# A change to a kernel

A Trainium2 kernel in Tile. Each change is traced through the code before it is run; then its result is given, and at the end why.

## The inputs

From the reference program:

~~~python
D_MODEL = 2048
BATCH = 1
SEQ = 1024
DEPTH = 1
GRID_W = 64
PLE_DIM = 256
D_ATTN = 1024
N_HEADS = 8
N_KV_HEADS = 2
HEAD_DIM = D_ATTN // N_HEADS
ROPE_THETA = 10000.0
Q_BLOCK = 128
D_SSM = 1024
SSM_GROUP = 16
N_SSM_GROUPS = D_SSM // SSM_GROUP
SSM_STATE = 64
DT_MIN = 0.001
DT_MAX = 0.1
D_MIX = D_ATTN + D_SSM
D_KV = N_KV_HEADS * HEAD_DIM
IN_SPLITS = (D_ATTN, D_KV, D_KV, D_ATTN, D_SSM, D_SSM)
D_IN = sum(IN_SPLITS)
EPS = 1e-6
kernel_name = "hybrid_gqa_axialrope_bis5_block"
~~~

The reference program's inputs, by name, type and shape:

~~~text
x: float32 [1, 1024, 2048]
p: float32 [1, 1, 1024, 256]
norm_mix: float32 [1, 2048]
w_in: float32 [1, 2048, 4608]
q_norm: float32 [1, 128]
k_norm: float32 [1, 128]
ssm_a_re: float32 [1, 2, 64, 64]
ssm_a_im: float32 [1, 2, 64, 64]
ssm_log_dt: float32 [1, 2, 64]
ssm_b_re: float32 [1, 2, 64, 64, 16]
ssm_b_im: float32 [1, 2, 64, 64, 16]
ssm_c_re: float32 [1, 2, 64, 16, 64]
ssm_c_im: float32 [1, 2, 64, 16, 64]
ssm_d: float32 [1, 1024]
w_glu: float32 [1, 1024, 2048]
b_glu: float32 [1, 2048]
w_out: float32 [1, 2048, 2048]
norm_ple: float32 [1, 2048]
w_ple_gate: float32 [1, 2048, 2048]
w_ple_proj: float32 [1, 256, 2048]
norm_final: float32 [2048]
~~~

## The kernel

This version passes the check below. Parts that the changes do not touch are left out, as marked.

~~~python
import math
from contextlib import ExitStack
import concourse.bass as bass
import concourse.tile as tile
from concourse import mybir
from concourse.masks import make_identity
from concourse._compat import with_exitstack
F32 = mybir.dt.float32
F32R = mybir.dt.float32r
I32 = mybir.dt.int32
ALU = mybir.AluOpType
AF = mybir.ActivationFunctionType
AX = mybir.AxisListType
SEQ = 1024
# ... lines 15 to 42 left out
def ssm_params(nc, pool, are, aim, ldt, sgn, prm_a, prm_b):
# ... lines 44 to 50 left out
    def tt(a, b, op, out=None, eng=nc.vector):
        out = new() if out is None else out
        ops.append(lambda: eng.tensor_tensor(g(out), g(a), g(b), op))
# ... lines 54 to 56 left out
    def ts(a, s1, op0, s2=None, op1=None, out=None):
        out = new() if out is None else out
        if s2 is None:
            ops.append(lambda: nc.vector.tensor_scalar(g(out), g(a), s1, None, op0))
        else:
            ops.append(lambda: nc.vector.tensor_scalar(g(out), g(a), s1, s2, op0, op1))
        return out
    def stt(a, s, b, op0, op1, out=None):
        out = new() if out is None else out
        ops.append(lambda: nc.vector.scalar_tensor_tensor(g(out), g(a), s, g(b), op0, op1))
# ... lines 67 to 74 left out
    def pow2(n):
        t = ts(n, 127.0, ALU.add, 8388608.0, ALU.mult)
        i = new(I32)
        ops.append(lambda: nc.vector.tensor_copy(g(i), g(t)))
# ... lines 79 to 98 left out
    def copy(out, a, eng=nc.vector):
        ops.append(lambda: eng.tensor_copy(g(out), g(a)))
    def power(re, im, k, rot):
        pl = nc.gpsimd
        n = 1 << k
        if k == 0:
            ops.append(lambda: pl.memset(prm_a[:, :, re], 1.0))
            ops.append(lambda: pl.memset(prm_a[:, :, im], 0.0))
# ... lines 107 to 113 left out
        by = [Lazy(lambda i=i: g(rot[:, i])[:, :, None].to_broadcast(sh)) for i in range(2)]
# ... lines 115 to 132 left out
    half = ts(k, 0.5, ALU.mult)
    d = tt(half, rnd(half), ALU.subtract)
# ... lines 135 to 144 left out
    for _ in range(3):
# ... lines 146 to 160 left out
    ops.append(lambda: pl.tensor_scalar(prm_a[:, :, P_G : P_G + 8], prm_a[:, :, P_G + 16 : P_G + 24], -1.0, None, ALU.mult))
# ... lines 162 to 167 left out
    ops.append(lambda: nc.vector.reciprocal(g(rden), g(den)))
# ... lines 169 to 174 left out
    ops.append("table a")
    e0 = pair()
    ops.append(lambda: nc.vector.memset(g(e0[:, 0]), 1.0))
    ops.append(lambda: nc.vector.memset(g(e0[:, 1]), 0.0))
# ... lines 179 to 190 left out
    for a, b in ((P_E + 16, P_E), (P_W, P_W + 16), (P_W + 8, P_W + 8)):
        ops.append(lambda a=a, b=b: nc.vector.tensor_scalar(
            prm_b.get()[:, :, b : b + 8], prm_b.get()[:, :, a : a + 8], -1.0, None, ALU.mult))
    ops.append("table b")
    return ops
class Kernel:
# ... lines 197 to 203 left out
    W_DMA, W_SPLIT = 4, 2
    SSM_PERIOD = 13
    def __init__(self, ctx, tc, ins, out):
        self.tc, self.nc, self.ctx = tc, tc.nc, ctx
        self.i, self.out = ins, out
        def pool(name, **kw):
            return ctx.enter_context(tc.tile_pool(name=name, **kw))
        self.const = pool("const", bufs=1)
        self.big = pool("big", bufs=self.NBIG)
        self.wp = pool("wp", bufs=4)
        self.sm = pool("sm", bufs=1)
        self.ps = pool("ps", bufs=1, space=bass.MemoryType.PSUM)
# ... lines 216 to 218 left out
    def bg(self, gen):
        self.bgs.append(gen)
    def tick(self):
        self.nt += 1
        for g in list(self.bgs):
            try:
                next(g)
            except StopIteration:
                self.bgs.remove(g)
        if self.fq and self.fq[0][0] <= self.nt and (not self.paced or self.nt % 5 != 4):
            self.fill(*self.fq.pop(0)[1:])
# ... lines 230 to 241 left out
        return self.ps.tile([128, SEQ], F32, name=name, tag="A", bufs=2)
    def psC(self, name, shape=(128, 512)):
        return self.ps.tile(list(shape), F32, name=name, tag="C", bufs=4)
    @staticmethod
    def half(h):
        return slice(512 * h, 512 * h + 512)
    def split(self, H, L, src, scale=None):
        nc = self.nc
        if scale is None:
            nc.scalar.copy(H, src)
            nc.vector.tensor_tensor(L, src, H.bitcast(F32), ALU.subtract)
        else:
            nc.scalar.activation(H, src, AF.Copy, scale=scale)
            nc.vector.scalar_tensor_tensor(L, src, scale, H.bitcast(F32), ALU.mult, ALU.subtract)
    def split_pool(self, H, L, src):
        nc = self.nc
        nc.gpsimd.tensor_copy(H, src)
        nc.gpsimd.tensor_tensor(L, src, H.bitcast(F32), ALU.subtract)
# ... lines 260 to 291 left out
    def w_plan(self):
        q = []
        def tile_(w, nk):
            q.extend((w[:, 128 * j : 128 * min(j + 4, nk)], min(4, nk - j)) for j in range(0, nk, 4))
        w_in = self.i["w_in"]
        first = self.order[:2]
        for j in range(4):
            for kind, n in first:
                q.append((w_in[self.COL[kind] + n, :, self.half(j)], 4))
        for kind, n in self.order[2:]:
            tile_(w_in[self.COL[kind] + n], KD)
        self.w_end = len(q)
        for _ in range(2):
# ... lines 305 to 310 left out
    def w_dma(self):
        src, k = self.wq[len(self.w_raw)]
        raw = self.wp.tile([128, 512], F32, name="wraw", tag="wraw", bufs=3)
        self.nc.sync.dma_start(raw[:, : k * 128], src)
        self.w_raw.append(raw)
    def w_split(self):
        n = len(self.w_hl)
        k = self.wq[n][1]
        H = self.wp.tile([128, 4, 128], F32R, name="wH", tag="wH", bufs=4)
        L = self.wp.tile([128, 4, 128], F32R, name="wL", tag="wL", bufs=4)
        self.split(H[:, :k], L[:, :k], self.w_raw[n].rearrange("p (k m) -> p k m", m=128)[:, :k])
        self.w_raw[n] = None
        self.w_hl.append((H, L))
    def w_next(self):
        n = self.wi
        while len(self.w_raw) < min(n + self.W_DMA + 1, self.w_end):
# ... lines 327 to 329 left out
        while len(self.w_hl) < min(n + self.W_SPLIT + 1, self.w_end):
# ... lines 331 to 335 left out
    def sw_plan(self):
# ... lines 337 to 342 left out
        ):
            for pr in pairs:
                self.su.append([w[n][:, 128 * k : 128 * k + 512] for n in pr for k in (k0, k0 + 4)])
        self.sr, self.shl, self.sg = {}, {}, 0
    def sw_dma(self, u, blocks):
        if u < len(self.su):
            for j in blocks:
                r = self.bk.tile([128, 512], F32, name="sraw", tag="sraw", bufs=6)
# ... lines 351 to 354 left out
            self.sr[o] = self.wp.tile([128, 512], F32, name="wraw", tag="wraw", bufs=3)
        eng = self.nc.vector if 18 <= u < 23 else self.nc.gpsimd
        eng.tensor_tensor(self.sr[o], self.sr[a], self.sr[b], op)
    def sw_prep(self, g):
# ... lines 359 to 363 left out
        H = self.wp.tile([128, 4, 128], F32R, name="wH", tag="wH", bufs=4)
        L = self.wp.tile([128, 4, 128], F32R, name="wL", tag="wL", bufs=4)
        raw = self.sr[src].rearrange("p (k m) -> p k m", m=128)
        hp = self.ps.tile([128, 4, 128], F32, name="hp", tag="A", bufs=2)
        self.nc.scalar.copy(H, raw)
        self.nc.scalar.copy(hp, H.bitcast(F32))
        self.nc.vector.tensor_tensor(L, raw, hp, ALU.subtract)
        self.shl[g] = (H, L)
# ... lines 372 to 374 left out
        elif i == 1:
            self.sw_sum(u, A11, A11, A21, ALU.subtract)
            del self.sr[A21]
        elif i == 2:
            self.sw_sum(u, A12, A12, S2, ALU.subtract)
            del self.sr[S2]
        elif i == 3:
            del self.sr[A11]
            self.sw_dma(u + 1, (0, 1))
        elif i == 4:
            del self.sr[S1]
        elif i == 5:
# ... lines 387 to 390 left out
    def sw_next(self):
# ... lines 392 to 396 left out
        return self.shl.pop(g)
    def consts(self):
# ... lines 399 to 409 left out
        self.ones = c.tile([128, 128], F32, name="ones")
        nc.gpsimd.memset(self.ones, 1.0)
        self.dT = c.tile([64, NG], F32, name="dT")
        self.rope_t = c.tile([128, 2, 64], F32, name="rope_t")
        self.Bm = []
        for j in range(2):
            t = c.tile([128, 2, 2, 48], F32, name=f"Bm{j}")
            nc.gpsimd.memset(t, 0.0)
            self.Bm.append(t)
        self.rq = c.tile([128, NH * T], F32, name="rq")
        self.rqs = c.tile([128, NH * T], F32, name="rqs")
        self.rk = c.tile([128, T], F32, name="rk")
        self.ev = c.tile([128, T], F32, name="ev")
        self.xsq = c.tile([128, SEQ], F32, name="xsq")
    def scratch(self):
        def d(name, shape=(128, SEQ)):
            return self.dr.tile(list(shape), F32, name=name)
        self.d_u = [d(f"d_u{n}", (T, 128, C)) for n in range(8)]
        self.d_y = [d(f"d_y{n}", (T, 128, C)) for n in range(8)]
        self.d_ga = [d(f"d_ga{n}") for n in range(8)]
        self.d_gs = [d(f"d_gs{n}") for n in range(8)]
        self.d_q = [d(f"d_q{n}") for n in range(NH)]
        self.d_k = [d(f"d_k{n}") for n in range(NKV)]
        self.d_v = [d(f"d_v{n}") for n in range(NKV)]
        self.d_o = [d(f"d_o{n}") for n in range(NH)]
        self.d_y2 = [d(f"d_y2_{n}") for n in range(8)]
        self.d_ms = [d(f"d_ms{n}") for n in range(8)]
        self.d_p = [d(f"d_p{n}") for n in range(KD)]
        self.d_h = [d(f"d_h{n}") for n in range(KD)]
        self.d_t = [[d(f"d_t{s}_{k}", (2, 128, SEQ)) for k in range(4)] for s in range(4)]
        self.d_g = [d(f"d_g{n}") for n in range(KD)]
        self.d_pa = d("d_pa", (128, NG, NPA))
        self.d_pb = d("d_pb", (128, NG, NPB))
    def x_dma(self, k):
        if k >= KD:
            return
        xt = self.xp.tile([128, SEQ], F32, name="xraw", tag="xraw", bufs=5)
        for s in [self.half(0), self.half(1)] if k == 0 else [slice(0, SEQ)]:
            self.nc.sync.dma_start(xt[:, s], self.i["xT"][k][:, s])
        self.xraw.append(xt)
    def x_split(self, k):
        H = self.b4(f"hH{k}", dt=F32R)
        L = self.b4(f"hL{k}", dt=F32R)
        self.hH.append(H)
        self.hL.append(L)
        for s in [self.half(0), self.half(1)] if k == 0 else [slice(0, SEQ)]:
            self.split(H[:, s], L[:, s], self.xraw[k][:, s], self.g_mix[:, k : k + 1])
    def x_sq(self, k):
        nc = self.nc
        xt = self.xraw[k]
        self.xraw[k] = None
        if k == 0:
            nc.scalar.activation(self.xsq, xt, AF.Square)
            return
        sq = self.xp.tile([128, SEQ], F32, name="xq", tag="xq", bufs=2)
        nc.scalar.activation(sq, xt, AF.Square)
        nc.vector.tensor_tensor(self.xsq, self.xsq, sq, ALU.add)
    def x_rstd(self):
        self.rstd = self.xsq
        pc = self.colsum([self.xsq[:, self.half(h)] for h in range(2)])
        yield
        self.rsqrt(pc, DM, self.rk)
        self.nc.vector.tensor_scalar(self.ev, pc, EPS / DM, EPS * EPS, ALU.mult, ALU.add)
        dg = [self.spread(self.rk[:, 4 * h : 4 * h + 4]) for h in range(2)]
        for _ in range(4):
            yield
        for h in range(2):
            r = self.rows(dg[h])
            self.nc.vector.tensor_copy(self.xsq[:, self.half(h)], r)
        yield
    def mm_k(self, ps, w, kk, k):
        nc = self.nc
        H, L = w
        rH, rL = self.hH[k], self.hL[k]
        for h in range(2):
            s = self.half(h)
            nc.tensor.matmul(ps[h], H[:, kk, :], rH[:, s], start=(k == 0), stop=False)
            nc.tensor.matmul(ps[h], H[:, kk, :], rL[:, s], start=False, stop=False)
        for h in range(2):
            nc.tensor.matmul(ps[h], L[:, kk, :], rH[:, self.half(h)], start=False, stop=(k == KD - 1))
# ... lines 490 to 502 stand in the diff
        self.nc.vector.tensor_tensor(z, ps[h], self.rstd[:, self.half(h)], ALU.mult)
        return z, self.half(h)
    def fin_u(self, j, ps):
        for h in range(2):
            z, s = self.evac(ps, h)
            yield
            self.nc.sync.dma_start(
                self.d_u[j][4 * h : 4 * h + 4].rearrange("t f c -> f t c"), z.rearrange("p (t c) -> p t c", t=4)
            )
    def fin_gate(self, dst, ps):
        for h in range(2):
            z, s = self.evac(ps, h)
            self.nc.scalar.activation(z, z, AF.Silu)
            yield
            yield
            self.nc.sync.dma_start(dst[:, s], z)
    def fin_ga(self, j, ps):
        return self.fin_gate(self.d_ga[j], ps)
    def fin_gs(self, j, ps):
        return self.fin_gate(self.d_gs[j], ps)
    def fin_v(self, j, ps):
        nc = self.nc
        zs = [self.evac(ps, h) for h in range(2)]
        for _ in range(8):
            yield
        os_ = []
        for z, s in zs:
            pc = self.psC("vtr")
            for b in range(4):
                nc.tensor.transpose(pc[:, 128 * b : 128 * b + 128], z[:, 128 * b : 128 * b + 128], self.ident)
            o = self.t2k("tq")
            nc.scalar.copy(o, pc)
            os_.append((o, s))
            yield
        for o, s in os_:
            yield
            nc.sync.dma_start(self.d_v[j][:, s], o)
    def rope_ap(self, which, p, h):
        n = p.stop - p.start
        if p.start < 64:
            return self.rope_t[p, which, 0:16][:, None, :, None].to_broadcast((n, 4, 16, 8))
        a = self.rope_t[p, which, 32 * h : 32 * h + 32].rearrange("p (t j) -> p t j", t=4)
        return a[:, :, None, :].to_broadcast((n, 4, 16, 8))
    def rope(self, z, dst):
        nc = self.nc
        def v4(a):
            return a.rearrange("p (t b j) -> p t b j", t=4, j=8)
        t2 = self.t2k("t4", (128, SEQ))
        for a in range(4):
            b = a ^ 1
            nc.sync.dma_start(t2[32 * b : 32 * b + 32], z[32 * a : 32 * a + 32])
        for _ in range(4):
            yield
        for h in range(2):
            s = self.half(h)
            for p in (slice(0, 64), slice(64, 128)):
                nc.vector.tensor_tensor(v4(t2[p, s]), v4(t2[p, s]), self.rope_ap(1, p, h), ALU.mult)
                nc.vector.tensor_tensor(v4(z[p, s]), v4(z[p, s]), self.rope_ap(0, p, h), ALU.mult)
                yield
            nc.vector.tensor_tensor(z[:, s], z[:, s], t2[:, s], ALU.add)
        yield
        yield
        nc.sync.dma_start(dst, z)
    def evac_qk(self, ps, g):
        nc = self.nc
        z = self.t2k("zz", (128, SEQ))
        sq = [self.t2k("tq") for _ in range(2)]
        for h in range(2):
            nc.scalar.activation(z[:, self.half(h)], ps[h], AF.Copy, scale=g)
        for h in range(2):
            nc.scalar.activation(sq[h], ps[h], AF.Square)
        return z, sq
    def fin_q(self, j, ps):
        nc = self.nc
        z, sq = self.evac_qk(ps, self.g_q)
        yield
        yield
        thread = self.rope(z, self.d_q[j])
        for _ in range(7):
            next(thread)
            yield
        pc = self.colsum(sq)
        next(thread)
        yield
        nc.vector.tensor_copy(self.rq[:, T * j : T * j + T], pc)
        yield from thread
# ... lines 589 to 592 left out
    def fin_k(self, j, ps):
        nc = self.nc
        z, sq = self.evac_qk(ps, self.g_k)
        for _ in range(7):
# ... lines 597 to 601 left out
        for _ in range(9):
            yield
        for h in range(2):
            s = self.half(h)
# ... lines 606 to 608 left out
        yield from self.rope(z, self.d_k[j])
    def params(self, pool):
# ... lines 611 to 626 left out
        ):
            if op == "table a":
                nc.sync.dma_start(self.d_pa, prm_a)
                for _ in range(12):
                    yield
            elif op == "table b":
# ... lines 633 to 706 left out
    def ssm(self):
# ... lines 708 to 715 left out
        for _ in range(9):
            yield
        WT = self.ssm_WT(E)
        for _ in range(3):
# ... lines 720 to 725 left out
        for b in range(nb):
# ... lines 727 to 789 left out
            for _ in range(2):
# ... lines 791 to 796 left out
            for _ in range(2):
# ... lines 798 to 826 left out
    def load_split(self, name, src, raw, pool=False):
        H, L = self.b4(name + "H", dt=F32R), self.b4(name + "L", dt=F32R)
        raw = self.t2k(raw, (128, SEQ))
        self.nc.sync.dma_start(raw, src)
        yield
        for h in range(2):
            yield
            s = self.half(h)
            if pool:
                self.split_pool(H[:, s], L[:, s], raw[:, s])
            else:
                self.split(H[:, s], L[:, s], raw[:, s])
        self.att[name] = (H, L)
# ... lines 840 to 843 left out
    def attn_scores(self, b):
# ... lines 845 to 848 left out
        S = self.psA(f"S{h}_{t}")
        qs = slice(C * t, C * t + C)
        for n in range(2):
            s = self.half(n)
            nc.tensor.matmul(S[:, s], qH[:, qs], kH[:, s], start=True, stop=False)
            nc.tensor.matmul(S[:, s], qH[:, qs], kL[:, s], start=False, stop=False)
        for n in range(2):
            s = self.half(n)
# ... lines 857 to 874 left out
    def attn_tr(self, P, PT, bi):
        nc = self.nc
        for hf in range(2):
            pc = self.psC("ptr", (128, 4, 128))
            for b in range(4):
                nc.tensor.transpose(pc[:, b], P[:, 512 * hf + 128 * b : 512 * hf + 128 * b + 128], self.ident)
            H, L = PT[hf]
            o = slice(128 * bi, 128 * bi + 128)
            nc.scalar.copy(H[:, :, o], pc)
            nc.vector.tensor_tensor(L[:, :, o], pc, H[:, :, o].bitcast(F32), ALU.subtract)
    def attn_pv(self, o, PT, h, hf):
        nc = self.nc
        vH, vL = self.att[f"v{h // REP}"]
        H, L = PT[hf]
        for k in range(4):
            kt = 4 * hf + k
            ks = slice(128 * kt, 128 * kt + 128)
            nc.tensor.matmul(o, vH[:, ks], H[:, k], start=(kt == 0), stop=False)
            nc.tensor.matmul(o, vH[:, ks], L[:, k], start=False, stop=False)
            nc.tensor.matmul(o, vL[:, ks], H[:, k], start=False, stop=(kt == 7))
    def attn_first(self):
# ... lines 896 to 898 left out
        yield from self.load_split("k0", self.d_k[0], "zz")
        yield from self.load_split("q0", self.d_q[0], "t4")
        yield from self.load_split("v0", self.d_v[0], "zz")
        self.load_ga(0)
    def attn_next(self, h):
        if h % REP == 0:
            yield from self.load_split(f"k{h // REP}", self.d_k[h // REP], "zz", True)
            yield from self.load_split(f"v{h // REP}", self.d_v[h // REP], "t4", True)
        yield from self.load_split(f"q{h}", self.d_q[h], "zz" if h % 2 else "t4", True)
        self.load_ga(h)
    def attention(self):
        nc = self.nc
        NB = NH * T
        P, PT = {}, {}
        for b in range(NB + 4):
            if b < NB:
                h, t = b // T, b % T
                if t == 1 and h + 1 < NH:
                    self.bg(self.attn_next(h + 1))
                st = self.attn_scores(b)
            if 1 <= b <= NB:
                pm = P[b - 1]
                nc.vector.reciprocal(pm[1][:, 3:4], pm[1][:, 2:3])
            if b < NB:
                self.attn_max(*st)
            self.tick()
            c = b - 2
            if 0 <= c < NB:
                if c % 2 == 0:
                    PT[c // 2] = [
                        (self.b4("PTH", (128, 4, 256), F32R), self.b4("PTL", (128, 4, 256), F32R)) for _ in range(2)
                    ]
                self.attn_tr(P.pop(c)[0], PT[c // 2], c % 2)
            if 1 <= b <= NB:
                self.attn_norm(*P[b - 1])
            if b < NB:
                P[b] = self.attn_exp(*st)
            yield b
            c = b - 4
            if c >= 0:
                h, pr = c // T, (c % T) // 2
                if c % 2 == 0:
                    self.o_ps = self.psC("pv", (128, 256))
                self.attn_pv(self.o_ps, PT[c // 2], h, c % 2)
                if c % 2 == 1:
                    del PT[c // 2]
                    ga = self.att[f"ga{h}"]
                    s = slice(256 * pr, 256 * pr + 256)
                    nc.vector.tensor_tensor(ga[:, s], self.o_ps, ga[:, s], ALU.mult)
                    if pr == 3:
                        nc.sync.dma_start(self.d_o[h], ga)
            self.tick()
    def hl(self, name):
        return self.b4(name, (128, 2, 512), F32R)
    def put(self, X, key, src, gain=None, pool=False, wait=6):
        x = self.hl("st")
        self.nc.sync.dma_start(x[:, 1].bitcast(F32), src)
        self.fq.append((self.nt + wait, X, key, x, gain, pool))
    def fill(self, X, key, x, gain, pool):
        if pool:
            self.split_pool(x[:, 0], x[:, 1], x[:, 1].bitcast(F32))
        else:
            self.split(x[:, 0], x[:, 1], x[:, 1].bitcast(F32), gain)
        X[key] = (x[:, 0], x[:, 1])
    def y_prep(self, js, tiles):
# ... lines 964 to 966 left out
        for _ in range(5):
# ... lines 968 to 975 left out
    def t_make(self, s, src, four, k_wait, lag, gain=None):
        gp = self.nc.gpsimd
        for _ in range(13 if gain is not None else 0):
            yield
        def src_parts(a, n):
            return [a] if n == 1 else [a[:, self.half(0)], a[:, self.half(1)]]
        for k in range(4):
# ... lines 983 to 986 left out
            b = [x for p in two for t in p for x in ([t] if len(p) == 2 else [t[:, self.half(0)], t[:, self.half(1)]])]
            for _ in range(k_wait):
# ... lines 989 to 1002 left out
            for _ in range(lag):
# ... lines 1004 to 1007 left out
    def four_cyc(self):
        return [[self.cyc(), self.cyc()] for _ in range(2)]
# ... lines 1010 to 1028 left out
    def unit(self, X, thread, nxt, hook):
        nc = self.nc
        for i in range(7):
            H, L = self.sw_next()
            ps = self.psC("pr")
            for k in range(4):
# ... lines 1035 to 1038 left out
                nc.tensor.matmul(ps, H[:, k], x[0], start=(k == 0), stop=False)
                nc.tensor.matmul(ps, H[:, k], x[1], start=False, stop=False)
                nc.tensor.matmul(ps, L[:, k], x[0], start=False, stop=(k == 3))
                self.tick()
            thread.send(ps)
            if i == 3 and nxt is not None:
                next(nxt)
            hook(i)
    def later(self, n, *dmas):
        for _ in range(n):
# ... lines 1049 to 1051 left out
    def u_glu(self, n):
        nc = self.nc
        h0, h1 = self.half(0), self.half(1)
        bv, bg = self.b_glu[:, n : n + 1], self.b_glu[:, n + 8 : n + 9]
# ... lines 1056 to 1059 left out
        gs = self.bk.tile([128, SEQ], F32, name="cx", tag="cx", bufs=4)
        nc.sync.dma_start(gs, self.d_gs[n])
        ps = yield
        u1 = self.t2k("tz")
        nc.scalar.copy(u1, ps)
        ps = yield
# ... lines 1066 to 1068 left out
        ps = yield
        nc.vector.tensor_tensor(u1, ps, u1, ALU.add)
        ps = yield
        u2 = self.t2k("tz")
        nc.vector.tensor_tensor(u2, ps, u1, ALU.add)
        ps = yield
# ... lines 1075 to 1077 left out
        def half_1():
            yield
            nc.scalar.activation(g1, g1, AF.Sigmoid, bias=bg)
            yield
            nc.gpsimd.tensor_tensor(v(g1), v(g1), rev(gs[:, h1]), ALU.mult)
            for _ in range(5):
                yield
            nc.vector.tensor_tensor(v(gs[:, h1]), rev(u1), rev(g1), ALU.mult)
        def half_0():
            yield
            nc.scalar.activation(u2, u2, AF.Sigmoid, bias=bg)
# ... lines 1089 to 1091 left out
            for _ in range(5):
                yield
            nc.sync.dma_start(self.d_ms[n], gs)
        self.bg(half_1())
        ps = yield
        nc.vector.tensor_tensor(u1, ps, u1, ALU.add)
        ps = yield
        nc.vector.tensor_tensor(u2, ps, u2, ALU.add)
        self.bg(half_0())
        yield
    def u_out(self, m, src, dst, sq):
        nc = self.nc
        h0, h1 = self.half(0), self.half(1)
        r = []
        for j in range(2):
            t = self.bk.tile([128, SEQ], F32, name="cx", tag="cx", bufs=4)
            nc.sync.dma_start(t, src[2 * m + j])
            r.append(t)
        def add(x, h, u):
            nc.gpsimd.tensor_tensor(x[:, h], x[:, h], u, ALU.add)
        def done(x, h, ps):
            self.bg(close(x, h, ps))
        def close(x, h, ps):
            for _ in range(3):
                yield
            nc.vector.tensor_tensor(x[:, h], ps, x[:, h], ALU.add)
            if not sq:
                return
            yield
            yield
            acc = self.xsq[:, h]
            if m == 0 and x is r[0 if h is h0 else 1]:
                nc.scalar.activation(acc, x[:, h], AF.Square)
            else:
                s2 = self.t2k("tq")
                nc.scalar.activation(s2, x[:, h], AF.Square)
                yield
                nc.gpsimd.tensor_tensor(acc, acc, s2, ALU.add)
        ps = yield
        u1 = self.t2k("tz")
        nc.scalar.copy(u1, ps)
        add(r[0], h0, u1)
        ps = yield
        done(r[0], h0, ps)
        ps = yield
        nc.vector.tensor_tensor(u1, ps, u1, ALU.add)
        ps = yield
        u2 = self.t2k("tz")
        nc.vector.tensor_tensor(u2, ps, u1, ALU.add)
        add(r[1], h1, u2)
        add(r[1], h0, u2)
        ps = yield
        nc.vector.tensor_tensor(u1, ps, u1, ALU.add)
        add(r[0], h1, u1)
        done(r[1], h1, ps)
        ps = yield
        done(r[0], h1, ps)
        self.bg(self.later(8, (dst[2 * m], r[0])))
        ps = yield
        done(r[1], h0, ps)
        self.bg(self.later(8, (dst[2 * m + 1], r[1])))
        yield
    def u_gate(self, m):
        nc = self.nc
        h0, h1 = self.half(0), self.half(1)
        r = [self.bk.tile([128, SEQ], F32, name="cx", tag="cx", bufs=4) for _ in range(2)]
        ps = yield
        u1 = self.t2k("tz")
        nc.scalar.copy(u1, ps)
        ps = yield
        nc.vector.tensor_tensor(r[0][:, h0], ps, u1, ALU.add)
        ps = yield
        nc.vector.tensor_tensor(u1, ps, u1, ALU.add)
        ps = yield
        u2 = self.t2k("tz")
        nc.vector.tensor_tensor(u2, ps, u1, ALU.add)
        ps = yield
        nc.vector.tensor_tensor(u1, ps, u1, ALU.add)
        nc.vector.tensor_tensor(r[1][:, h1], ps, u2, ALU.add)
        ps = yield
        nc.vector.tensor_tensor(r[0][:, h1], ps, u1, ALU.add)
        self.bg(self.later(8, (self.d_g[2 * m], r[0])))
        ps = yield
# ... lines 1175 to 1181 stand in the diff
                H, L = self.w_next()
            while k not in xs:
                assert self.bgs or self.fq
                self.tick()
            x = xs[k]
            nc.tensor.matmul(ps, H[:, k % 4], x[0], start=(k == 0), stop=False)
            nc.tensor.matmul(ps, H[:, k % 4], x[1], start=False, stop=False)
# ... lines 1189 to 1194 stand in the diff
        pc = self.colsum([self.xsq[:, self.half(h)] for h in range(2)])
        yield
        self.rsqrt(pc, DM, self.rk[:, 0:8])
        dg = [self.spread(self.rk[:, 4 * h : 4 * h + 4]) for h in range(2)]
        for _ in range(10):
            yield
        for h in range(2):
# ... lines 1202 to 1214 stand in the diff
        if last:
# ... lines 1216 to 1222 stand in the diff
            s2 = self.t2k("tq")
            nc.scalar.activation(s2, hp, AF.Square)
            nc.gpsimd.tensor_tensor(acc, acc, s2, ALU.add)
        if hf == 1 and n % 3 == 2:
            nc.scalar.activation(hp, hp, AF.Copy, scale=self.g_fin[:, n : n + 1])
    def finish(self, hf, hs, acc):
        nc = self.nc
        if hf == 0:
            for _ in range(5):
                yield
        pc = self.colsum([acc])
        if hf == 1:
            part = self.t2k("tq", (128, 4))
            nc.vector.tensor_scalar(part, pc, 1.0, None, ALU.mult)
            pc = self.colsum([self.last_sq])
            nc.vector.tensor_tensor(part, pc, part, ALU.add)
            pc = part
        yield
        yield
        self.rsqrt(pc, DM, self.rk[:, 0:4])
        dg = self.spread(self.rk[:, 0:4])
        for _ in range(5):
            yield
        r = self.rows(dg)
        nc.scalar.copy(acc, r)
        for n in range(16):
            g = self.g_fin[:, n : n + 1]
            if hf == 1 and n % 3 == 2:
                nc.gpsimd.tensor_tensor(hs[n], hs[n], acc, ALU.mult)
            else:
                nc.vector.scalar_tensor_tensor(hs[n], hs[n], g, r if hf == 1 else acc, ALU.mult, ALU.mult)
            if hf == 0:
                self.bg(self.later(4, (self.out[n][:, self.half(hf)], hs[n])))
                yield
                yield
# ... lines 1258 to 1276 stand in the diff
    def gate(self, hf, hg, pT, nxt):
        nc = self.nc
        sl = self.half(hf)
        hs = []
        acc = self.t2k(("zz", "t4")[hf])
        def load(n):
            x = self.bk.tile([128, 2, 512], F32, name="cx", tag="cx", bufs=4)
# ... lines 1284 to 1305 stand in the diff
    def back(self, X):
        xT = [self.i["xT"][n] for n in range(KD)]
        stages = [
            (self.d_y2, self.u_glu),
            (self.d_o, lambda m: self.u_out(m, xT, self.d_p, False)),
            (self.d_ms, lambda m: self.u_out(m, self.d_p, self.d_h, True)),
            (self.d_h, self.u_gate),
        ]
        hg, pT = {}, {}
        self.paced = True
        units = [(s, u, stages[s][1](u)) for s in range(4) for u in range(8)]
        next(units[0][2])
        nX = {}
        for n, (s, u, thread) in enumerate(units):
            def hook(i):
                if n == 0 and i == 0:
                    self.put_product(X, 6, 0, self.d_y2)
                if u < 7:
                    if u == 6 and i == 6:
                        if s < 3:
                            self.put_product(nX, 0, s + 1, stages[s + 1][0])
                        else:
                            self.w_end = len(self.wq)
                            self.w_dma()
                            self.put_h(hg, 0, range(8, 13))
                elif s < 3:
                    if i < 6:
                        self.put_product(nX, i + 1, s + 1, stages[s + 1][0], wait=8)
                else:
                    if i == 0:
                        self.put_h(hg, 0, range(13, 16), wait=8)
                    elif i == 1:
                        self.w_dma()
                        self.w_dma()
                    elif i == 5:
                        for _ in range(2):
                            self.w_split()
                        self.bg(self.p_load(0, pT))
            if u == 1 and s < 2:
                self.bg(self.t_make(s + 1, stages[s + 1][0], self.four_sm, 14, 8))
            elif u == 3 and s == 2:
                self.bg(self.t_make(3, self.d_h, self.four_sm, 12, 6, self.g_ple))
            elif u == 1 and s == 3:
                self.bg(self.h_rstd())
            self.unit(X, thread, units[n + 1][2] if n + 1 < len(units) else None, hook)
            if u == 7:
                X, nX = nX, {}
        while self.bgs:
            self.tick()
        self.paced = False
        nxt = ({}, {})
        self.gate(0, hg, pT, nxt)
        self.gate(1, *nxt, None)
    COL = {"q": 0, "k": 8, "v": 10, "ga": 12, "u": 20, "gs": 28}
    order = [("u", j) for j in range(8)]
    for _a, _b in zip(
        [("k", 0), ("k", 1), ("v", 0), ("v", 1)] + [("q", j) for j in range(NH)],
        [("ga", j) for j in range(8)] + [("gs", j) for j in range(4)],
    ):
        order += [_a, _b]
    order += [("gs", j) for j in range(4, 8)]
    def run(self):
        self.hH, self.hL, self.xraw, self.att = [], [], [], {}
        self.consts()
        self.scratch()
        self.w_plan()
        self.sw_plan()
        first = [self.psA2("zf0"), self.psA2("zf1")]
        xpool = self.tc.tile_pool(name="xp", bufs=1)
        self.xp = xpool.__enter__()
        self.w_dma()
        self.x_dma(0)
        self.w_dma()
        self.x_dma(1)
        self.x_dma(2)
        self.x_dma(3)
        self.w_split()
        self.x_split(0)
        self.w_split()
        self.x_split(1)
        self.x_sq(0)
        for k in range(KD):
            if k % 4 == 0:
                w = [self.w_next(), self.w_next()]
            for n in range(2):
                self.mm_k(first[n], w[n], k % 4, k)
            self.x_dma(k + 4)
            if k + 2 < KD:
                self.x_split(k + 2)
            if k + 1 < KD:
                self.x_sq(k + 1)
        xpool.__exit__(None, None, None)
        prm_pool = self.tc.tile_pool(name="prm", bufs=1)
        pool = prm_pool.__enter__()
        params = self.params(pool)
        next(params)
        third = [self.psC("zt0"), self.psC("zt1")]
        kind, j = self.order[2]
        for k in range(KD):
            if k % 4 == 0:
                w = self.w_next()
            self.mm_k(third, w, k % 4, k)
            if k == 10:
                self.bg(params)
            if k == 1:
                self.bg(self.x_rstd())
            if k == 8:
                for n in range(2):
# ... lines 1414 to 1419 stand in the diff
                prm_pool.__exit__(None, None, None)
                ssm_pool = self.tc.tile_pool(name="ssm", bufs=1)
                self.sp = ssm_pool.__enter__()
                self.ssm_gen = self.ssm()
                self.bg(self.ssm_gen)
            if i == len(self.order) - 4:
                assert self.ssm_gen not in self.bgs
                self.bg(self.attn_first())
                self.bg(self.y_prep((6, 7), [self.b4("y6"), self.b4("y7")]))
# ... lines 1429 to 1439 stand in the diff
            elif b == NB - 6:
                assert tm not in self.bgs
                ssm_pool.__exit__(None, None, None)
                self.bk = self.ctx.enter_context(self.tc.tile_pool(name="bk", bufs=1))
                self.put_product(X, 0, 0, self.d_y2, pool=True, wait=2)
                self.sw_dma(0, range(4))
            elif b == NB - 4 or b == NB - 2:
                self.put_product(X, (b - NB + 6) // 2, 0, self.d_y2, pool=True, wait=2)
            elif b == NB:
                self.put_product(X, 3, 0, self.d_y2, wait=2)
            elif b == NB + 1:
                self.put_product(X, 4, 0, self.d_y2, wait=2)
            elif b == NB + 2:
                self.sw_prep(0)
            elif b == NB + 3:
                self.sw_prep(1)
        self.put_product(X, 5, 0, self.d_y2, wait=6)
        self.back(X)
        self.drain()
@with_exitstack
def kernel_body(ctx: ExitStack, tc: tile.TileContext, ins: dict, out: bass.AP):
    with tc.manual_schedule():
        Kernel(ctx, tc, ins, out).run()
def layout(inputs):
    import numpy as np
    a = {k: np.asarray(v) for k, v in inputs.items()}
    def tok(m):
        d = m.shape[-1]
        return m.reshape(C, T, d).transpose(2, 1, 0).reshape(d // 128, 128, SEQ)
    def w(m):
        k, n = m.shape
        return m.reshape(k // 128, 128, n // 128, 128).transpose(2, 1, 0, 3).reshape(n // 128, 128, k)
    def vec(v):
        return v.reshape(-1, 128).T
    def st(m):
        return m.transpose(0, 2, 1).reshape(128, NG)
    r = {}
    r["xT"] = tok(a["x"][0])
    r["pT"] = tok(a["p"][0, 0])
    r["w_in"] = w(a["w_in"][0])
    r["w_glu"] = w(a["w_glu"][0])
    r["w_out"] = w(a["w_out"][0])
    r["w_gate"] = w(a["w_ple_gate"][0])
    r["w_proj"] = w(a["w_ple_proj"][0])
    r["vec"] = np.concatenate(
        [
            vec(a["norm_mix"][0]),
            vec(a["norm_ple"][0]),
            vec(a["norm_final"]),
            vec(a["b_glu"][0]),
            vec(a["q_norm"][0]),
            vec(a["k_norm"][0]),
            np.zeros((128, 14), np.float32),
        ],
        axis=1,
    )
    r["dT"] = a["ssm_d"][0].reshape(NG, 16).T
    r["a_re"] = st(a["ssm_a_re"][0])
    r["a_im"] = st(a["ssm_a_im"][0])
    r["ldt"] = np.repeat(a["ssm_log_dt"][0][:, None, :], 64, axis=1).reshape(128, NG)
    b = lambda m: m.transpose(0, 2, 1, 3).reshape(128, NG, 16)
    c = lambda m: m.transpose(0, 3, 1, 2).reshape(128, NG, 16)
    r["bc"] = np.stack(
        [b(a["ssm_b_re"][0]), b(a["ssm_b_im"][0]), c(a["ssm_c_re"][0]), c(a["ssm_c_im"][0])], axis=2
    )
    inv = 10000.0 ** (-np.arange(32, dtype=np.float64) / 32)
    row = np.zeros((32, 64))
    row[:, :16] = inv[:, None] * np.arange(16)[None, :]
    colp = inv[:, None] * (np.arange(8)[:, None] + 8 * np.arange(8)[None, :]).reshape(1, 64)
    ang = np.concatenate([row, row, colp, colp], axis=0)
    sg = np.repeat(np.array([-1.0, 1.0, -1.0, 1.0]), 32)[:, None]
    r["rope"] = np.stack([np.cos(ang), np.sin(ang) * sg], axis=1).astype(np.float32)
    return {k: np.ascontiguousarray(v) for k, v in r.items()}
def unlayout(o):
    import numpy as np
    return np.ascontiguousarray(o.reshape(DM, T, C).transpose(2, 1, 0).reshape(1, SEQ, DM))
_INS = ["xT", "pT", "w_in", "w_glu", "w_out", "w_gate", "w_proj", "vec", "dT", "a_re", "a_im", "ldt", "bc", "rope"]
def kernel(**inputs):
    import concourse.bacc as _bacc
    import concourse.tile as _tile
    from concourse import mybir as _mybir
    from concourse.bass_utils import run_bass_kernel_spmd as _run
# ... lines 1522 to 1524 left out
    for name in _INS:
        arr = laid[name]
        arrays[f"in_{name}_dram"] = arr
        aps[name] = nc.dram_tensor(
            f"in_{name}_dram", arr.shape, _mybir.dt.from_np(arr.dtype), kind="ExternalInput"
        ).ap()
    out = nc.dram_tensor("out_0_dram", (KD, 128, SEQ), _mybir.dt.float32, kind="ExternalOutput").ap()
# ... lines 1532 to 1535 left out
~~~

## The check

Each version is built for the chip and then run in the instruction-level simulator with its race detector on. The run must end, and the outputs must be finite and agree with the reference within bounds. A version can fail by a data race, a semaphore race, a deadlock, NaN or inf, wrong values, a read of memory that it has not written, or a refusal by the build. The simulator fills memory that was never written with NaN and refuses most reads of bytes that still belong to an earlier tile. Tile gives a tile its slot at its first write; tiles of one tag take their slots in the order in which the code first writes them, while other ready work may be reordered; a deadlock over slots is found when the kernel is built.

## Change 1, to the kernel above

~~~diff
--- before.py
+++ after.py
@@ -490,13 +490,15 @@
     def psA2(self, name):
         t = self.psA(name)
         return [t[:, 0:512], t[:, 512:1024]]
-    def inproj(self, kind, n, ps=None):
+    def inproj(self, kind, n, ps=None, at=()):
         ps = self.psA2(f"z{kind}{n}") if ps is None else ps
         for k in range(KD):
             if k % 4 == 0:
                 w = self.w_next()
             self.mm_k(ps, w, k % 4, k)
             self.tick()
+            if k in at:
+                next(at[k])
         self.bg(getattr(self, "fin_" + kind)(n, ps))
     def evac(self, ps, h):
         z = self.t2k("tz")
@@ -1175,7 +1177,7 @@
         nc.vector.tensor_tensor(r[1][:, h0], ps, u2, ALU.add)
         self.bg(self.later(8, (self.d_g[2 * m + 1], r[1])))
         yield
-    def mm_half(self, ps, nk, xs):
+    def mm_half(self, ps, nk, xs, each=None):
         nc = self.nc
         for k in range(nk):
             if k % 4 == 0:
@@ -1189,6 +1191,8 @@
             nc.tensor.matmul(ps, L[:, k % 4], x[0], start=False, stop=(k == nk - 1))
             if k % 2:
                 self.tick()
+                if each:
+                    each(k)
     def h_rstd(self):
         for _ in range(8):
             yield
@@ -1202,13 +1206,17 @@
             self.nc.scalar.copy(self.xsq[:, self.half(h)], self.rows(dg[h]))
     def fin_g(self, hf, n, pg, pp, ho, gp, hp, acc):
         nc = self.nc
+        last = hf == 1 and n == 15
         t = self.t2k("tz")
         nc.vector.tensor_tensor(t, pg, gp, ALU.add)
         nc.vector.tensor_tensor(t, t, self.xsq[:, self.half(hf)], ALU.mult)
+        if not last:
+            yield
         nc.scalar.activation(t, t, AF.Sigmoid)
-        last = hf == 1 and n == 15
         if last:
             nc.scalar.activation(self.rk[:, 0:1], self.ones[:, 0:1], AF.Sqrt)
+        else:
+            yield
         nc.vector.tensor_tensor(t, pp, t, ALU.mult)
         eng = nc.vector if last else nc.gpsimd
         eng.tensor_tensor(hp, ho, t, ALU.add)
@@ -1216,7 +1224,9 @@
             self.last_sq = self.t2k("tq")
             nc.scalar.activation(self.last_sq, hp, AF.Square)
             return
-        yield
+        t = None
+        for _ in range(2):
+            yield
         if n == 0:
             nc.scalar.activation(acc, hp, AF.Square)
         else:
@@ -1258,19 +1268,22 @@
                 continue
             eng = nc.scalar if n % 2 else nc.sync
             eng.dma_start(self.out[n][:, self.half(hf)], hs[n])
-    def p_load(self, hf, pT):
-        raw = []
+    def p_raw(self, hf):
+        t = self.bk.tile([128, 2, 512], F32, name="cx", tag="cx", bufs=4)
         for k in range(2):
-            t = self.bk.tile([128, 512], F32, name="cx", tag="cx", bufs=4)
-            self.nc.sync.dma_start(t, self.i["pT"][k][:, self.half(hf)])
-            raw.append(t)
-        yield
-        yield
+            self.nc.sync.dma_start(t[:, k], self.i["pT"][k][:, self.half(hf)])
+        return t
+    def p_split(self, raw, pT):
         for k in range(2):
             H, L = (self.bk.tile([128, 512], F32R, name="sraw", tag="sraw", bufs=6) for _ in range(2))
-            self.split(H, L, raw[k])
+            self.split(H, L, raw[:, k])
             pT[k] = (H, L)
             yield
+    def p_load(self, hf, pT):
+        raw = self.p_raw(hf)
+        yield
+        yield
+        yield from self.p_split(raw, pT)
     def put_h(self, hg, hf, ks, wait=4):
         for k in ks:
             self.put(hg, k - 8, self.d_h[k][:, self.half(hf)], self.g_ple[:, k : k + 1], wait=wait)
@@ -1284,22 +1297,29 @@
             nc.sync.dma_start(x[:, 0], self.d_h[n][:, sl])
             nc.sync.dma_start(x[:, 1], self.d_g[n][:, sl])
             return x
-        x = load(0)
+        xs = {}
+        def each(k):
+            if k == 1 and n == 0:
+                xs[0] = load(0)
+            elif k == 5 and n < 15:
+                xs[n + 1] = load(n + 1)
+            if k == 3 and hf == 0 and n >= 8:
+                self.put_h(nxt[0], 1, [n])
         for n in range(16):
             if n % 2 == 0:
                 hp = self.b4(f"h{hf}_{n}", (128, 2, 512))
             pg = self.psC("pg")
-            if hf == 0 and n == 13:
-                self.put_h(nxt[0], 1, range(8, 16))
-            y = load(n + 1) if n < 15 else None
-            self.mm_half(pg, 8, hg)
+            self.mm_half(pg, 8, hg, each)
             pp = self.psC("pp")
             self.mm_half(pp, 2, pT)
             hs.append(hp[:, n % 2])
+            x = xs.pop(n)
             self.bg(self.fin_g(hf, n, pg, pp, x[:, 0], x[:, 1], hs[n], acc))
-            x = y
+            x = None
+            if (hf, n) == (0, 13):
+                raw = self.p_raw(1)
         if hf == 0:
-            self.bg(self.p_load(1, nxt[1]))
+            self.bg(self.p_split(raw, nxt[1]))
         else:
             self.drain()
         self.bg(self.finish(hf, hs, acc))
@@ -1414,6 +1434,8 @@
                     self.bg(getattr(self, "fin_" + self.order[n][0])(self.order[n][1], first[n]))
             self.tick()
         self.bg(getattr(self, "fin_" + kind)(j, third))
+        self.W_DMA, self.W_SPLIT = 5, 3
+        attn = self.attention()
         for i, (kind, j) in enumerate(self.order[3:]):
             if i == 5:
                 assert params not in self.bgs
@@ -1429,11 +1451,11 @@
             elif i >= len(self.order) - 7:
                 m = 2 * (i - len(self.order) + 7)
                 self.bg(self.y_prep((m, m + 1), [self.t2k("zz", (128, SEQ)), self.t2k("t4", (128, SEQ))]))
-            self.inproj(kind, j)
+            self.inproj(kind, j, at={13: attn} if i == len(self.order) - 4 else {})
         self.drain()
         X = {}
         NB = NH * T
-        for b in self.attention():
+        for b in attn:
             if b == 3:
                 tm = self.t_make(0, self.d_y2, self.four_cyc, 4, 4)
                 self.bg(tm)
~~~

### Trace

1. The diff, hunk by hunk.
- `inproj`: new `at` map; a generator is advanced after the tick of a given k.
- `mm_half`: optional `each(k)` after each tick.
- `fin_g`: three more yields in total for every n but the last; `t = None` (tags tz, C, cx).
- `p_raw`/`p_split`/`p_load`: one `[128, 2, 512]` cx tile replaces two `[128, 512]` ones.
- `gate`: x loads move to k=1/k=5, `put_h` spreads over n=8..15 at k=3, the raw load moves to n=13 and the split follows gate 0.
- `run`: `W_DMA, W_SPLIT = 5, 3` (tags wraw 3, wH/wL 4); `attn` created early and advanced once at k=13 of the last `inproj`.

2. Where does `at` fire? `order` has 8+24+4 = 36 entries, so `order[3:]` gives i=0..32 and `len(self.order) - 4` is 32, the last trip. `k in ()` and `k in {}` are both false elsewhere. At k=13 `next(attn)` runs b=0: scores, max, tick, exp, `yield b`. The later `for b in attn` starts at b=1. The printed hooks start at `b == 3`, so no hook is lost. The tick after `yield` runs on resumption. The nested `tick` is called from `inproj` after its own tick, outside any background generator, so no generator re-enters itself.

3. Are q0 and k0 present at k=13? `attn_first` is queued before the last `inproj`. Each `load_split` has three yields: k0 is stored on its 4th advance, q0 on its 7th. Ticks at k=0..13 give 14 advances. Up to seven extra waits in lines 896-898 still fit; those lines are left out. The printed part closes with margin 7. Both the H/L pairs are issued before the score matmuls, and dependencies order the engines. `rq` for head 0 was written by `fin_q` many projections earlier; the last q is i=27 and its thread ends long before i=32.

4. PSUM tag A, 2 slots. The last projection holds one slot; S0 needs the one of i=31. Its `fin_gs` evacuates both halves within the first few ticks of i=32, issued before k=13. S1 then takes whichever of the slots of S0 and the last projection is free; the last projection's `fin_gs` is flushed by `self.drain()`. Could S0's matmuls break the open accumulation? S is a separate `[128, SEQ]` tile of two banks and `first_mm` clears only its own bank, per the Trainium skill's PSUM page. Closed.

5. Does early attention starve the weights? k=12 is the last `w_next` of the projection, so matmuls k=14 and 15 use tiles already split. P in the big pool may take a slot of an h tile whose last matmul is k≤13, already issued; even waiting on k=14 or 15 gives no cycle, as those matmuls need nothing from the exp. NBIG is left out.

6. `W_SPLIT = 3` against wH/wL with 4 slots. `w_next(n)` splits to n+3, so n..n+3 are live: four. Tile n-1's matmuls precede `w_next(n)` in `inproj`, and `mm_half` likewise takes one at a time. The start phase that holds two at once, `w = [self.w_next(), self.w_next()]`, still runs at 2: n=5 splits to 7, live 4..7. Setting 3 there would have needed five; the assignment comes after it and after the third projection. Closed.

7. `W_DMA = 5` against wraw with 3 slots. Steady state: before `w_next(n)` splits reach n+2 and DMAs n+4; the new raw n+5 takes the slot of n+2, already split. Transition: the previous call left splits to n+1 and DMAs to n+3. Now n+4 takes the slot of n+1, but n+5 wants that of n+2, not yet split when this call begins. Would that deadlock at build? The same need arises at gate 0: `w_dma` ran three times and `w_split` twice, so unsplit raws would be n+2..n+5, four.

8. The body of the first `while` is lines 327-329, three lines, left out. A bare `self.w_dma()` takes one line, so the body or what follows it holds something more; a split before the DMA when three raws are pending would resolve both cases. Such a split of n+2 uses wH slots n..n+2 only, within four. The printed lines neither prove nor refute this; it stays an open risk, not a finding.

9. `fin_g` by ticks. One n has four ticks in the 8-chunk half (k=1,3,5,7) and one in the pp half: five. `fin_g(n)` advances: tick 1 adds and multiplies, tick 2 sigmoid, tick 3 reads pp, x and writes hp, tick 4 nothing, tick 5 square and accumulation. It ends in n+1's fifth tick, before `fin_g(n+1)` is queued, so the order on `acc` is kept. For n=15 of gate 1 no yield remains before `return`; `fin_g(14)` has ended by then and `drain()` runs it. `finish(0)` yields five times, so its `colsum([acc])` comes on advance 6, after `fin_g(0,15)` ended on advance 5. Closed exactly, with no slack.

10. PSUM tag C with pp read later. Sequence pg0, pp0, pg1, (finish's pc), pp1, pg2, (rows), with 4 slots. pp0 is read on tick 3 of n=1, in global tick 8; pg2 comes after tick 10. pc is allocated at tick 6 and read at tick 8; rows comes around tick 13, and pg1 is read at tick 11. Every release is issued before the reuse.

11. cx, 4 slots. `each` runs after `tick`. At k=5 of n, x(n-1) had its last read in that same tick, so x(n) and x(n+1) are live. x(0) is loaded at k=1 of n=0 and popped after pp; x(n+1) is loaded at n's k=5 and exists for `xs.pop(n+1)`. `n < 15` stops the last load. With raw: x12, x13, x14, raw, x15, then gate 1's x0, x1, x2. x15 takes x12's slot, last read at n=13 k=5; x2 takes raw's, split in gate 1's first two ticks. In `back`, `p_load` at unit 7, i=5 needs one slot instead of two, that of unit 6's first r; its `later(8)` DMA was issued in early unit 7, since each i gives four ticks.

12. `put_h(nxt[0], 1, [n])` for n=8..15 gives keys 0..7, each once, with gain column k, as before. The last is put at n=15 k=3 and due four ticks later: k=5, k=7, pp, then gate 1's k=1. `mm_half` waits with `while k not in xs`, and fq is FIFO. Big-pool peak is again 8 st + 8 st + 8 h tiles, merely reached with an earlier start. `each` reads the loop variable n at call time, which is the current one.

13. `p_split`: `raw[:, k]` is `[128, 512]`, matching H and L. `raw` is bound at (0,13) and used only for hf=0. sraw has 6 slots: four old pT tiles have all matmuls issued by n=15, so the four new ones fit. pT keys exist after two ticks of gate 1; the first pp comes after four. DMAs into both halves of one tile are tracked writes for the split.

14. Weighing. No printed line shows a failure. The riskiest access is the raw n+5 load into wraw at the change of depth, closed if lines 327-329 split first; a slot deadlock would be met at build. Second is the early use of q0/k0, closed by 14 advances against 7. The forecast is a pass with that remaining doubt.

Verdict before the run: it passes the check (chance of passing: 79 in 100).

### Result

The version passed the check. It also gave the right result on a Trainium2 chip.

## Why change 1 passed

A near version deadlocked:

~~~text
DeadlockException: Deadlock detected!
Tile sraw_19050 (needed by I-19052, InstTensorCopy from kernel.py::251) is waiting for a slot of tag 'sraw' (without tag= or offset=, a tile's tag is its name) of pool 'bk' (bufs=6); all of that tag's slots are held by sraw_18079, sraw_18080, sraw_18086, sraw_18087, sraw_19037, sraw_19038.
Tile wraw_19071 (needed by I-19072, InstDMACopy from kernel.py::314) is waiting for a slot of tag 'wraw' (without tag= or offset=, a tile's tag is its name) of pool 'wp' (bufs=3); all of that tag's slots are held by wraw_18993, wraw_19023, wraw_19055.
[cut]
~~~

From that version to this one:

~~~diff
--- before.py
+++ after.py
@@ -1269,18 +1269,20 @@
             eng = nc.scalar if n % 2 else nc.sync
             eng.dma_start(self.out[n][:, self.half(hf)], hs[n])
-    def p_load(self, hf, pT):
-        raw = []
+    def p_raw(self, hf):
+        t = self.bk.tile([128, 2, 512], F32, name="cx", tag="cx", bufs=4)
         for k in range(2):
-            t = self.bk.tile([128, 512], F32, name="cx", tag="cx", bufs=4)
-            self.nc.sync.dma_start(t, self.i["pT"][k][:, self.half(hf)])
-            raw.append(t)
-        yield
-        yield
+            self.nc.sync.dma_start(t[:, k], self.i["pT"][k][:, self.half(hf)])
+        return t
+    def p_split(self, raw, pT):
         for k in range(2):
             H, L = (self.bk.tile([128, 512], F32R, name="sraw", tag="sraw", bufs=6) for _ in range(2))
-            self.split(H, L, raw[k])
-            raw[k] = None
+            self.split(H, L, raw[:, k])
             pT[k] = (H, L)
             yield
+    def p_load(self, hf, pT):
+        raw = self.p_raw(hf)
+        yield
+        yield
+        yield from self.p_split(raw, pT)
     def put_h(self, hg, hf, ks, wait=4):
         for k in ks:
@@ -1316,6 +1318,8 @@
             x = None
             if (hf, n) == (0, 13):
-                self.bg(self.p_load(1, nxt[1]))
-        if hf == 1:
+                raw = self.p_raw(1)
+        if hf == 0:
+            self.bg(self.p_split(raw, nxt[1]))
+        else:
             self.drain()
         self.bg(self.finish(hf, hs, acc))
~~~

The tight place is tag `sraw` of pool `bk`, `bufs=6`. The four `pT` tiles of gate 0 stay live until the `pp` matmuls of n=15, and the second `pT` needs four more. Here only `raw = self.p_raw(1)` runs at n=13; it takes one `cx` slot. The splits come after the loop, from `self.bg(self.p_split(raw, nxt[1]))`. Every gate 0 matmul then already stands ahead of them.

The near version queued `self.p_load(1, nxt[1])` at n=13. Its third and fourth advances are the ticks at k=5 and k=7 of n=14. The first split took `sraw_19037` and `sraw_19038`. The second needed `sraw_19050` while `sraw_18079`, `sraw_18080`, `sraw_18086` and `sraw_18087`, the old `pT`, still had readers at n=14 and n=15. I-19052 is the copy in `split`, issued on ScalarE, whose order the kernel fixes as written with `tc.manual_schedule()`. Later weight splits stand behind it on that queue, and the `pp` matmuls that free the old tiles need such weights. The `wraw_19071` wait is likely a consequence: raws are not split, so their slots stay held.

The deciding rule, a slot is free only after its tile's last reader, comes from the message and the code. The gate 1 splits land in its ticks k=1 and k=3, before its first `pp`.

The trace in hindsight. The forecast was right. Step 13 decided it: it counts six `sraw` slots and places the splits after the old tiles' last matmuls.

Step 9 is false in "Closed exactly, with no slack": `fin_g(0,15)` ends on advance 5 and `finish` calls `colsum([acc])` on advance 6, one advance later.

Steps 7 and 8 left the `wraw` wait open. The pass settles that neither the change of depth nor the start of gate 0 deadlocks; the split-first body guessed in step 8 stays unprinted. Step 3 rested on unprinted lines for the waits in `attn_first`, step 5 on `NBIG`, and step 10 on the unprinted `colsum`, `spread` and `rows`.

To carry over. When a load-and-split helper is moved earlier across a loop, count old and new tiles of its tag together, and check that the last reader of the old ones is issued before the first write that needs their slots. A raw load may be moved ahead separately if its own tag has room.
